# Loading of the output-projection weights and the start of the first block in the route-and-retrieve phase

A Trainium2 kernel in raw Bass, reviewed for correctness before it was run.

## The reference

~~~python
import math
import jax, jax.numpy as jnp
from jax import lax
import numpy as np
D_MODEL = 1024
BATCH = 1
SEQ = 1024
DEPTH = 1
CHUNK = 64
Q_BLOCK = 128
SB_HEADS = 8
SB_HEAD_DIM = 64
SB_WIDTH = SB_HEADS * SB_HEAD_DIM
CA_HEADS = 8
CA_HEAD_DIM = 64
CA_WIDTH = CA_HEADS * CA_HEAD_DIM
CA_LEFT_CHUNKS = 8
CA_BAND = (CA_LEFT_CHUNKS + 1) * CHUNK
CA_PAD = CA_LEFT_CHUNKS * CHUNK
REL_CLIP = 128
N_REL = 2 * REL_CLIP + 1
IN_COLS = 3 * SB_WIDTH + 3 * CA_WIDTH + 2 * D_MODEL
PEER_HEADS = 8
PEER_N_KEYS = 128
PEER_N_EXPERTS = PEER_N_KEYS * PEER_N_KEYS
PEER_QUERY_DIM = 256
PEER_HALF = PEER_QUERY_DIM // 2
PEER_TOPK = 16
PEER_TOKEN_BLOCK = 128
RMS_EPS = 1e-6
NEG_INF = -1e30
kernel_name = "hybrid_stickbreak_chunkattn_peer"
def rmsnorm(x, g):
    xf = x.astype(jnp.float32)
    y = xf * lax.rsqrt(jnp.mean(xf * xf, axis=-1, keepdims=True) + RMS_EPS)
    return (y * g.astype(jnp.float32)).astype(x.dtype)
def split_in_proj(p):
    widths = (SB_WIDTH,) * 3 + (CA_WIDTH,) * 3 + (D_MODEL, D_MODEL)
    cuts = np.cumsum(widths)[:-1].tolist()
    return jnp.split(p, cuts, axis=-1)
def stick_breaking_attention(q, k, v):
    B, S, H, Dh = q.shape
    scale = 1.0 / math.sqrt(Dh)
    kf = k.astype(jnp.float32)
    vf = v.astype(jnp.float32)
    key_pos = jnp.arange(S)
    def one_block(i):
        start = i * Q_BLOCK
        qb = lax.dynamic_slice_in_dim(q, start, Q_BLOCK, axis=1).astype(jnp.float32)
        z = jnp.einsum('bqhd,bkhd->bhqk', qb, kf) * scale
        qpos = start + jnp.arange(Q_BLOCK)
        causal = (key_pos[None, :] < qpos[:, None])[None, None]
        log_1m = jnp.where(causal, jax.nn.log_sigmoid(-z), 0.0)
        after = lax.cumsum(log_1m, axis=3, reverse=True) - log_1m
        w = jnp.where(causal, jnp.exp(jax.nn.log_sigmoid(z) + after), 0.0)
        return jnp.einsum('bhqk,bkhd->bqhd', w, vf)
    out = lax.map(one_block, jnp.arange(S // Q_BLOCK))
    return jnp.moveaxis(out, 0, 1).reshape(B, S, H, Dh)
def chunked_rel_attention(q, k, v, rel_table):
    B, S, H, Dh = q.shape
    scale = 1.0 / math.sqrt(Dh)
    kp = jnp.pad(k, ((0, 0), (CA_PAD, 0), (0, 0), (0, 0)))
    vp = jnp.pad(v, ((0, 0), (CA_PAD, 0), (0, 0), (0, 0)))
    rel = jnp.arange(CHUNK)[:, None] + CA_PAD - jnp.arange(CA_BAND)[None, :]
    bias = rel_table.astype(jnp.float32)[:, jnp.clip(rel, -REL_CLIP, REL_CLIP) + REL_CLIP]
    def one_chunk(c):
        start = c * CHUNK
        qc = lax.dynamic_slice_in_dim(q, start, CHUNK, axis=1).astype(jnp.float32)
        kb = lax.dynamic_slice_in_dim(kp, start, CA_BAND, axis=1).astype(jnp.float32)
        vb = lax.dynamic_slice_in_dim(vp, start, CA_BAND, axis=1).astype(jnp.float32)
        s = jnp.einsum('bqhd,bkhd->bhqk', qc, kb) * scale + bias[None]
        valid = (start - CA_PAD + jnp.arange(CA_BAND)) >= 0
        s = jnp.where(valid[None, None, None, :], s, NEG_INF)
        p = jax.nn.softmax(s, axis=-1)
        return jnp.einsum('bhqk,bkhd->bqhd', p, vb)
    out = lax.map(one_chunk, jnp.arange(S // CHUNK))
    return jnp.moveaxis(out, 0, 1).reshape(B, S, H, Dh)
def peer_ffn(h, w_query, sub_keys, expert_u, expert_v):
    B, S, D = h.shape
    tokens = h.reshape(B * S // PEER_TOKEN_BLOCK, PEER_TOKEN_BLOCK, D)
    keys_f = sub_keys.astype(jnp.float32)
    def one_block(xb):
        xf = xb.astype(jnp.float32)
        q = (xb @ w_query).astype(jnp.float32).reshape(PEER_TOKEN_BLOCK, PEER_HEADS, 2, PEER_HALF)
        scores = jnp.einsum('thpc,hpnc->thpn', q, keys_f)
        top_v, top_i = lax.top_k(scores, PEER_TOPK)
        cand_v = (top_v[:, :, 0, :, None] + top_v[:, :, 1, None, :]).reshape(
            PEER_TOKEN_BLOCK, PEER_HEADS, PEER_TOPK * PEER_TOPK)
        cand_i = (top_i[:, :, 0, :, None] * PEER_N_KEYS + top_i[:, :, 1, None, :]).reshape(
            PEER_TOKEN_BLOCK, PEER_HEADS, PEER_TOPK * PEER_TOPK)
        best_v, best_pos = lax.top_k(cand_v, PEER_TOPK)
        expert_idx = jnp.take_along_axis(cand_i, best_pos, axis=-1)
        g = jax.nn.softmax(best_v, axis=-1)
        u = expert_u[expert_idx].astype(jnp.float32)
        a = jax.nn.gelu(jnp.einsum('thkd,td->thk', u, xf), approximate=False)
        vsel = expert_v[expert_idx].astype(jnp.float32)
        return jnp.einsum('thk,thkd->td', g * a, vsel).astype(xb.dtype)
    out = lax.map(one_block, tokens)
    return out.reshape(B, S, D)
def setup_inputs(seed: int = 0) -> dict:
    key = jax.random.key(seed)
    ks = jax.random.split(key, 16)
    f32 = jnp.float32
    nrm = lambda k, shape, s: jax.random.normal(k, shape, f32) * s
    return {
        "x": nrm(ks[0], (BATCH, SEQ, D_MODEL), 1.0),
        "norm_mix": 1.0 + nrm(ks[1], (DEPTH, D_MODEL), 0.02),
        "w_in": nrm(ks[2], (DEPTH, D_MODEL, IN_COLS), D_MODEL ** -0.5),
        "w_sb_proj": nrm(ks[3], (DEPTH, SB_WIDTH, D_MODEL), SB_WIDTH ** -0.5),
        "w_ca_proj": nrm(ks[4], (DEPTH, CA_WIDTH, D_MODEL), CA_WIDTH ** -0.5),
        "ca_rel_bias": nrm(ks[5], (DEPTH, CA_HEADS, N_REL), 0.5),
        "w_out": nrm(ks[6], (DEPTH, D_MODEL, D_MODEL), D_MODEL ** -0.5),
        "norm_ffn": 1.0 + nrm(ks[7], (DEPTH, D_MODEL), 0.02),
        "peer_w_query": nrm(ks[8], (DEPTH, D_MODEL, PEER_HEADS * PEER_QUERY_DIM), D_MODEL ** -0.5),
        "peer_sub_keys": nrm(ks[9], (DEPTH, PEER_HEADS, 2, PEER_N_KEYS, PEER_HALF), PEER_HALF ** -0.5),
        "peer_u": nrm(ks[10], (DEPTH, PEER_N_EXPERTS, D_MODEL), D_MODEL ** -0.5),
        "peer_v": nrm(ks[11], (DEPTH, PEER_N_EXPERTS, D_MODEL), 0.5),
        "norm_final": 1.0 + nrm(ks[12], (D_MODEL,), 0.02),
    }
def reference(x, norm_mix, w_in, w_sb_proj, w_ca_proj, ca_rel_bias, w_out, norm_ffn,
              peer_w_query, peer_sub_keys, peer_u, peer_v, norm_final):
    B, S, _ = x.shape
    for layer in range(DEPTH):
        h = rmsnorm(x, norm_mix[layer])
        proj = h @ w_in[layer]
        q_sb, k_sb, v_sb, q_ca, k_ca, v_ca, gate_sb, gate_ca = split_in_proj(proj)
        sb4 = lambda t: t.reshape(B, S, SB_HEADS, SB_HEAD_DIM)
        ca4 = lambda t: t.reshape(B, S, CA_HEADS, CA_HEAD_DIM)
        o_sb = stick_breaking_attention(sb4(q_sb), sb4(k_sb), sb4(v_sb)).reshape(B, S, SB_WIDTH)
        o_ca = chunked_rel_attention(ca4(q_ca), ca4(k_ca), ca4(v_ca),
                                     ca_rel_bias[layer]).reshape(B, S, CA_WIDTH)
        br_sb = (o_sb.astype(x.dtype) @ w_sb_proj[layer]).astype(jnp.float32)
        br_ca = (o_ca.astype(x.dtype) @ w_ca_proj[layer]).astype(jnp.float32)
        merged = (jax.nn.sigmoid(gate_sb.astype(jnp.float32)) * br_sb
                  + jax.nn.sigmoid(gate_ca.astype(jnp.float32)) * br_ca)
        x = x + merged.astype(x.dtype) @ w_out[layer]
        h2 = rmsnorm(x, norm_ffn[layer])
        x = x + peer_ffn(h2, peer_w_query[layer], peer_sub_keys[layer],
                         peer_u[layer], peer_v[layer])
    return rmsnorm(x, norm_final)
_drawn_inputs = setup_inputs
def setup_inputs(seed=0):
    import zlib
    import numpy as np
    out = dict(_drawn_inputs(seed))
    spreads = {}
    factors = {}
    for name, (base, spread) in spreads.items():
        noise = np.random.default_rng([zlib.crc32(name.encode()), seed]).standard_normal(out[name].shape)
        drawn = base * np.exp(spread * noise) if base else spread * noise
        out[name] = __import__('jax').numpy.asarray(drawn.astype(out[name].dtype))
    for name, factor in factors.items():
        out[name] = (out[name] * factor).astype(out[name].dtype)
    return out
~~~

## The kernel before

This version passed the check below.

Parts that the change does not touch are left out, as marked.

~~~python
from contextlib import ExitStack
import concourse.bass as bass
from concourse import mybir
ALU = mybir.AluOpType
ACT = mybir.ActivationFunctionType
F32 = mybir.dt.float32
F32R = mybir.dt.float32r
I32 = mybir.dt.int32
U32 = mybir.dt.uint32
AX_X = mybir.AxisListType.X
P = 128
D = 1024
S = 1024
NB = S // P
NC = D // P
HD = 64
HEADS = 8
WIDTH = HEADS * HD
NCT = WIDTH // P
HALF = 512
EPS = 1e-6
MASKED = -1e30
CHUNK = 64
LOWEST = -3.0e38
BAND = 5 * P
REL = 128
NREL = 2 * REL + 1
EXT = BAND + P
PH = 8
NK = 128
NS = 2 * PH
TOPK = 16
NEXP = NK * NK
EXP_AND_LN = 6
NSEL = PH * TOPK
# ... lines 36 to 39 left out
def normalise_and_project(nc, x, norm_mix, w_in, rel_reversed, ident, h_hi, h_lo, qkT_dram, v_dram, ext_dram, bias_dram):
    XR = 4
    COLS = HALF // 2
    RAW = 3
    PER_ATT = 3 * WIDTH // COLS
    CHUNKS = 2 * PER_ATT
    UNITS = 4
    with ExitStack() as ctx:
        def sb(name, shape, dt=F32):
            return ctx.enter_context(nc.sbuf_tensor(name, shape, dt))
        def sem(name):
            return ctx.enter_context(nc.semaphore(name))
# ... lines 52 to 68 left out
        turned = ctx.enter_context(nc.psum_tensor("turned", [P, 2, NC, P], F32))
        acc = ctx.enter_context(nc.psum_tensor("proj_acc", [P, UNITS, HALF], F32))
# ... lines 71 to 179 left out
        def _(dve):
# ... lines 181 to 197 left out
            def rest_of_h(b):
                tokens = slice(b * P, (b + 1) * P)
                dve.wait_ge(h_hi_set, b + 1)
                nc.vector.tensor_tensor(h_lo[:, :, tokens], h[:, b % 2, :, :], h_hi[:, :, tokens].bitcast(F32), ALU.subtract).then_inc(h_lo_set, 1)
# ... lines 202 to 231 left out
        def _(pe):
# ... lines 233 to 239 left out
            def unit(k, u):
# ... lines 241 to 248 left out
                if n < 2:
                    cols, tokens = slice(u % 2 * P, (u % 2 + 1) * P), slice((u // 2) * HALF, (u // 2 + 1) * HALF)
                    for c in range(NC):
                        mm = split_matmul(nc, acc[:, u, :], w_hi[:, slot, c, cols], w_lo[:, slot, c, cols],
                                          h_hi[:, c, tokens], h_lo[:, c, tokens], c == 0, c == NC - 1)
                else:
                    for t in range(2):
                        tokens = slice((2 * u + t) * P, (2 * u + t + 1) * P)
                        for c in range(NC):
                            mm = split_matmul(nc, acc[:, u, t * COLS:(t + 1) * COLS], h_hi[:, c, tokens], h_lo[:, c, tokens],
# ... lines 259 to 270 left out
def stick_breaking(nc, qkT_dram, v_dram, neg_suffix_r, neg_ones, ident_r, masked_r, oT_dram, ca_qk, ca_qk_in):
    LARGE = 30.0
    SLOTS = 6
    PARTS = 3
    WSLOTS = 3
    AHEAD = 4
    STEPS = [(t, j, max(0, j - 4 * t) * P) for t in range(2) for j in range(4 * t + 3, -1, -1)]
    NSTEP = 2 * len(STEPS)
    step = [(h, *STEPS[i]) for i in range(len(STEPS)) for h in range(2)]
    LAST = [n for n, (h, t, j, c0) in enumerate(step) if j == 0]
    with ExitStack() as ctx:
        def sb(name, shape, dt=F32):
            return ctx.enter_context(nc.sbuf_tensor(name, shape, dt))
        def sem(name):
            return ctx.enter_context(nc.semaphore(name))
# ... lines 286 to 295 left out
        z = ctx.enter_context(nc.psum_tensor("sb_z", [P, SLOTS, HALF], F32))
        o = ctx.enter_context(nc.psum_tensor("sb_o", [HD, 2, HALF], F32))
# ... lines 298 to 306 left out
        PAIRS = HEADS // 2
# ... lines 308 to 350 left out
        TOTALS = adds_before(NSTEP)
        @block.tensor
        def _(pe):
            def scores(i, n):
# ... lines 355 to 358 left out
                diag = j >= 4 * t
                keys, queries = slice(j * P, (j + 1) * P), slice(t * HALF + c0, (t + 1) * HALF)
                mm = split_matmul(nc, z[:, n % SLOTS, c0:], qk[:, h, 1, 0, keys], qk[:, h, 1, 1, keys],
                                  qk[:, h, 0, 0, queries], qk[:, h, 0, 1, queries], True, True)
# ... lines 363 to 483 left out
def chunk_attention(nc, qkT_dram, v_dram, ident, bias_dram, oT_dram, qk, qk_in, w_in, wg, wg_in):
    SLOTS = 2
    ROWS = 8
    LAG = 4
    step = [(h, qb, min(qb, 4) + 1) for qb in range(NB) for h in range(2)]
    NSTEP = len(step)
    PAIRS = HEADS // 2
    with ExitStack() as ctx:
        def sb(name, shape, dt=F32):
            return ctx.enter_context(nc.sbuf_tensor(name, shape, dt))
        def sem(name):
            return ctx.enter_context(nc.semaphore(name))
# ... lines 496 to 503 left out
        s = ctx.enter_context(nc.psum_tensor("ca_s", [P, SLOTS, 2, HALF], F32))
        turned = ctx.enter_context(nc.psum_tensor("ca_turned", [P, 2 * HALF], F32))
        o = ctx.enter_context(nc.psum_tensor("ca_o", [HD, 2, HALF], F32))
# ... lines 507 to 557 left out
        def _(pe):
            def scores(i, n):
# ... lines 560 to 563 left out
                for part, (a, b) in enumerate(parts(nk)):
                    k0 = (qb - nk + 1) * P
                    queries, keys = slice(qb * P, (qb + 1) * P), slice(k0 + a, k0 + b)
                    mm = split_matmul(nc, s[:, n % SLOTS, part, 0:b - a], qk[:, h, 0, 0, queries], qk[:, h, 0, 1, queries],
                                      qk[:, h, 1, 0, keys], qk[:, h, 1, 1, keys], True, True)
# ... lines 569 to 653 left out
def gate_and_merge(nc, w_in, w_sb_proj, w_ca_proj, h_hi, h_lo, oT_dram, mT_dram, wg, wg_in):
    with ExitStack() as ctx:
        def sb(name, shape, dt=F32):
            return ctx.enter_context(nc.sbuf_tensor(name, shape, dt))
        def sem(name):
            return ctx.enter_context(nc.semaphore(name))
# ... lines 660 to 668 left out
        acc = ctx.enter_context(nc.psum_tensor("merge_acc", [P, 2, 4, HALF], F32))
# ... lines 670 to 676 left out
        PAIRS = NC // 2
# ... lines 678 to 707 left out
        def _(pe):
            def turn(i):
                for j in range(2):
                    pe.wait_ge(w_lo_set, 4 * i + 2 * j + 1)
                    for u in range(2):
                        cols = slice(u * HALF, (u + 1) * HALF)
                        n = 2 * j + u
                        pe.wait_ge(merged_set, 4 * i + n - 1 if n >= 2 else 4 * i)
                        for a in range(2):
                            for c in range(NC):
                                mm = split_matmul(nc, acc[:, u, a, :], wg_hi[:, j, a, c, :], wg_lo[:, j, a, c, :],
                                                  h_hi[:, c, cols], h_lo[:, c, cols], c == 0, c == NC - 1)
                        mm.then_inc(gates_full, 1)
                        pe.wait_ge(w_lo_set, 4 * i + 2 * j + 2)
                        for a in range(2):
                            for c in range(NCT):
                                if isinstance(i, int) and i == 0 and n == 0:
                                    pe.wait_ge(o_lo_set, a * NCT + c + 1)
                                mm = split_matmul(nc, acc[:, u, 2 + a, :], wp_hi[:, j, a, c, :], wp_lo[:, j, a, c, :],
                                                  oT_hi[:, a, c, cols], oT_lo[:, a, c, cols], c == 0, c == NCT - 1)
                        mm.then_inc(branches_full, 1)
            turn(0)
# ... lines 730 to 773 left out
                    if n == 2 and not last:
                        rest_of_w(i + 1, 0)
                    dve.wait_ge(gate_set, 4 * i + n + 1)
                    dve.wait_ge(branches_full, 4 * i + n + 1)
                    nc.vector.tensor_tensor(gate[:, u, :, :], gate[:, u, :, :], acc[:, u, 2:4, :], ALU.mult).then_inc(part_set, 1)
                    dve.wait_ge(part_set, 4 * i + n + 1)
                    dve.wait_ge(stored[u], 16 * (2 * i + n // 2))
                    nc.vector.tensor_tensor(merged[:, u, :], gate[:, u, 0, :], gate[:, u, 1, :], ALU.add).then_inc(merged_set, 1)
            rest_of_w(0, 0)
            for k in range(2 * NCT):
                o_hi = oT_hi[:, k // NCT, k % NCT, :].bitcast(F32)
                dve.wait_ge(o_hi_set, k + 1)
                nc.vector.tensor_tensor(oT_lo[:, k // NCT, k % NCT, :], o_stage[k % 3].rearrange("p a n -> p (a n)"), o_hi, ALU.subtract).then_inc(o_lo_set, 1)
            rest_of_w(0, 1)
            turn(0, False)
            with dve.Fori(1, PAIRS - 1) as i:
                turn(i, False)
            turn(PAIRS - 1, True)
def route_and_retrieve(nc, x, w_out, norm_ffn, w_query, keysT, expert_u, expert_v, norm_final, ident, mT_dram, out):
    RU = 4
    RV = 4
    SLOTS = NSEL
    QG = NS * NK // HALF
    GH = PH // QG
    GL = NS // QG
    GE = GH * TOPK
    with ExitStack() as ctx:
        def sb(name, shape, dt=F32):
            return ctx.enter_context(nc.sbuf_tensor(name, shape, dt))
        def sem(name):
            return ctx.enter_context(nc.semaphore(name))
        wo = sb("w_out_sb", [P, NC, D])
        wq = sb("w_query_sb", [P, NC, QG * HALF])
        keys = sb("keys", [P, NS, NK])
        g2 = sb("g2", [P, D])
        gf = sb("gf", [P, D])
        u_rows = sb("u_rows", [P, RU, D])
        v_rows = sb("v_rows", [P, RV, D])
        x1n, x1c = sb("x1_next", [P, D]), sb("x1_now", [P, D])
        h2n, h2c = sb("h2_next", [P, D]), sb("h2_now", [P, D])
        q = sb("query", [P, NS * NK])
        qT = sb("queryT", [P, NS, NK])
        scores = sb("scores", [P, NS, NK])
        scores2 = sb("scores2", [P, NS, NK])
        mblk = q[:, 0:D].rearrange("p (c t) -> p c t", t=P)
        h2T = scores2[:, NS - NC:, :]
        junk = scores2[:, 0:NC, :].rearrange("p a n -> p (a n)")
        cand = q[:, :].rearrange("p (h n) -> p h n", h=PH)
        cand2 = qT[:, :, :].rearrange("p (h a) n -> p h (a n)", a=2)
        hot = scores2[:, :, :].rearrange("p a (b i) -> p (a b) i", i=TOPK)
        diag = sb("diag", [P, RV, P])
        tv = sb("top_values", [P, NS, TOPK])
        ti = sb("top_index", [P, NS, TOPK], U32)
        bv = sb("best_values", [P, PH, TOPK])
        bp = sb("best_pos", [P, PH, TOPK], U32)
        bij = sb("best_ij", [P, 2, NSEL], U32)
        eij = sb("expert_ij", [P, 2, NSEL])
        iota = sb("iota", [P, TOPK])
        shifted = sb("shifted", [P, PH, TOPK])
        mass = sb("gate_mass", [P, PH])
        minv = sb("gate_inv", [P, PH])
        gate_n, gate_c = sb("gate_next", [P, NSEL]), sb("gate_now", [P, NSEL])
        idx_n, idx_c = sb("index_next", [P, NSEL], I32), sb("index_now", [P, NSEL], I32)
        dots = sb("dots", [P, NSEL])
        gel = sb("gelu", [P, NSEL])
        wts = sb("expert_wts", [P, NSEL])
        eps = sb("eps2", [P, 1])
        ss, root, rstd = sb("ss2", [P, 1]), sb("root2", [P, 1]), sb("rstd2", [P, 1])
        ssy, rooty, rstdy = sb("ssy", [P, 1]), sb("rooty", [P, 1]), sb("rstdy", [P, 1])
        front = ctx.enter_context(nc.psum_tensor("front", [P, 4, HALF], F32))
        sums = ctx.enter_context(nc.psum_tensor("sums", [P, 2, HALF], F32))
        wo_in = [sem("wo_in0"), sem("wo_in1")]
        g2_in, keys_in, gf_in, eps_set, iota_set = sem("g2_in"), sem("keys_in"), sem("gf_in"), sem("eps2_set"), sem("iota_set")
        m_in, x_in = sem("m_in"), sem("xb_in")
        wq_in = [sem(f"wq_in{i}") for i in range(QG)]
        unit_full, unit_taken = sem("unit_full"), sem("unit_taken")
        x1_set, sq_set, root_set, rstd_set, h2_set = sem("x1_set"), sem("sq2_set"), sem("root2_set"), sem("rstd2_set"), sem("h2_set")
        search = sem("search")
        shift_set, gexp_set, gate_set = sem("shift_set"), sem("gexp_set"), sem("gate_n_set")
        idx_set, idx_moved, gate_moved, now_set = sem("idx_set"), sem("idx_moved"), sem("gate_moved"), sem("now_set")
        u_in = [sem(f"u_in{i}") for i in range(RU)]
        v_in = [sem(f"v_in{i}") for i in range(RV)]
        dot_set, gel_set, wts_set, diag_set = sem("dot_set"), sem("gel_set"), sem("expert_wts_set"), sem("diag_set")
        v_free, y_set, ysq_set, yroot_set, yrstd_set, yout_set = (sem("v_free"), sem("y_set"), sem("ysq_set"), sem("yroot_set"),
                                                                  sem("yrstd_set"), sem("yout_set"))
        y_stored, search_passed, pool_passed = sem("y_stored"), sem("search_passed"), sem("pool_passed")
        x_rows = x.rearrange("a (b p) d -> (a b) p d", p=P)
        out_rows = out.rearrange("a (b p) d -> (a b) p d", p=P)
        wq_rows = w_query[0].rearrange("(c p) n -> p c n", p=P)
        def unit(u, b):
            bank = front[:, u % 4, :]
            if u < 2:
                if u == 0:
                    nc.tensor.wait_ge(m_in, 16 * b + 16)
                nc.tensor.wait_ge(unit_taken, 14 * b)
                nc.tensor.wait_ge(wo_in[u], 16)
                for c in range(NC):
                    mm = nc.tensor.matmul(bank, mblk[:, c, :], wo[:, c, u * HALF:(u + 1) * HALF], start=(c == 0), stop=(c == NC - 1))
            elif u < 4:
                nc.tensor.wait_ge(h2_set, b + 1)
                for c in range(4):
                    k = 4 * (u - 2) + c
                    mm = nc.tensor.transpose(bank[:, c * P:(c + 1) * P], h2n[:, k * P:(k + 1) * P], ident[:, :])
            elif (u - 4) % 3 == 0:
                nc.tensor.wait_ge(unit_taken, 14 * b + max(2, u - 5))
                g = (u - 4) // 3
                nc.tensor.wait_ge(wq_in[g], 16)
                for c in range(NC):
                    mm = nc.tensor.matmul(bank, h2T[:, c, :], wq[:, c, g * HALF:(g + 1) * HALF], start=(c == 0), stop=(c == NC - 1))
            else:
                nc.tensor.wait_ge(unit_taken, 14 * b + u - 2)
                for c in range(GL):
                    k = GL * ((u - 4) // 3) + c
                    if (u - 4) % 3 == 1:
                        mm = nc.tensor.transpose(bank[:, c * P:(c + 1) * P], q[:, k * P:(k + 1) * P], ident[:, :])
                    else:
                        nc.tensor.wait_ge(keys_in, 16)
                        mm = nc.tensor.matmul(bank[:, c * P:(c + 1) * P], qT[:, k, :], keys[:, k, :], start=True, stop=True)
            mm.then_inc(unit_full, 1)
        def take(u, b):
            nc.scalar.wait_ge(unit_full, 16 * b + u + 1)
            nc.scalar.wait_ge(idx_set, QG * b)
            g = (u - 4) // 3
            if u < 4:
                dst = h2T[:, 4 * (u - 2):4 * (u - 1), :]
            elif (u - 4) % 3 == 0:
                dst = q[:, g * HALF:(g + 1) * HALF]
            elif (u - 4) % 3 == 1:
                dst = qT[:, GL * g:GL * (g + 1), :]
            else:
                dst = scores[:, GL * g:GL * (g + 1), :]
            nc.scalar.activation(dst, front[:, u % 4, :], ACT.Copy).then_inc(unit_taken, 1)
        def search_norm_act(b):
            nc.scalar.wait_ge(x1_set, 2 * b + 2)
            nc.scalar.wait_ge(idx_set, QG * b - 2 if not isinstance(b, int) or b else 0)
            nc.scalar.activation(junk, x1n[:, :], ACT.Square, accum_out=ss[:, :]).then_inc(sq_set, 1)
            nc.scalar.wait_ge(sq_set, b + 1)
            nc.scalar.activation(root[:, :], ss[:, :], ACT.Sqrt, scale=1.0 / D, bias=eps[:, 0:1]).then_inc(root_set, 1)
        def search_x1(b, u):
            nc.vector.wait_ge(unit_full, 16 * b + u + 1)
            nc.vector.wait_ge(x_in, 16 * b + 16)
            cols = slice(u * HALF, (u + 1) * HALF)
            nc.vector.tensor_tensor(x1n[:, cols], front[:, u, :], x1n[:, cols], ALU.add).then_inc(x1_set, 1)
        def search_h2(b):
            nc.vector.wait_ge(root_set, b + 1)
            nc.vector.reciprocal(rstd[:, :], root[:, :]).then_inc(rstd_set, 1)
            nc.vector.wait_ge(rstd_set, b + 1)
            nc.vector.scalar_tensor_tensor(h2n[:, :], x1n[:, :], rstd[:, 0:1], g2[:, :], op0=ALU.mult, op1=ALU.mult).then_inc(h2_set, 1)
        LISTS, SUMS, PICK = 5 * GL, 5 * GL + 1, 5 * GL + 1 + 5 * GH
        NSEARCH = PICK + 10
        PIECES = 20
        def search_piece(b, g, piece):
            def after_step(n):
                nc.vector.wait_ge(search, QG * NSEARCH * b + NSEARCH * g + n)
                nc.vector.sem_inc(search_passed, 1)
            lists, heads, experts = slice(GL * g, GL * g + GL), slice(GH * g, GH * g + GH), slice(GE * g, GE * g + GE)
            if piece < 5:
                if piece == 0:
                    nc.vector.wait_ge(unit_taken, 14 * b + 5 + 3 * g)
                if piece == 2 and GL * g + GL > NS - NC:
                    nc.vector.wait_ge(unit_full, 16 * b + 14)
                if piece or g or not isinstance(b, int) or b:
                    after_step(piece * GL)
                for l in range(GL * g, GL * g + GL):
                    if piece == 0:
                        step = nc.vector.max(tv[:, l, 0:8], scores[:, l, :])
                    elif piece == 1:
                        step = nc.vector.max_index(ti[:, l, 0:8], tv[:, l, 0:8], scores[:, l, :])
                    elif piece == 2:
                        step = nc.vector.match_replace(scores2[:, l, :], tv[:, l, 0:8], scores[:, l, :], LOWEST)
                    elif piece == 3:
                        step = nc.vector.max(tv[:, l, 8:16], scores2[:, l, :])
                    else:
                        step = nc.vector.max_index(ti[:, l, 8:16], tv[:, l, 8:16], scores2[:, l, :])
                    step.then_inc(search, 1)
            elif piece == 5:
                after_step(LISTS)
                first = tv[:, lists, :][:, 0::2, :].unsqueeze(3).to_broadcast([P, GH, TOPK, TOPK])
                second = tv[:, lists, :][:, 1::2, :].unsqueeze(2).to_broadcast([P, GH, TOPK, TOPK])
                nc.vector.tensor_tensor(cand[:, heads, :].rearrange("p h (i j) -> p h i j", j=TOPK), first, second, ALU.add).then_inc(search, 1)
            elif piece < 11:
                rnd = piece - 6
                after_step(SUMS + rnd * GH)
                for h in range(GH * g, GH * g + GH):
                    if rnd == 0:
                        step = nc.vector.max(bv[:, h, 0:8], cand[:, h, :])
                    elif rnd == 1:
                        step = nc.vector.max_index(bp[:, h, 0:8], bv[:, h, 0:8], cand[:, h, :])
                    elif rnd == 2:
                        step = nc.vector.match_replace(cand2[:, h, :], bv[:, h, 0:8], cand[:, h, :], LOWEST)
                    elif rnd == 3:
                        step = nc.vector.max(bv[:, h, 8:16], cand2[:, h, :])
                    else:
                        step = nc.vector.max_index(bp[:, h, 8:16], bv[:, h, 8:16], cand2[:, h, :])
                    step.then_inc(search, 1)
            elif piece == 11:
                after_step(PICK)
                flat = bp[:, heads, :].rearrange("p h k -> p (h k)")
                nc.vector.tensor_single_scalar(bij[:, 0, experts], flat, 4, ALU.logical_shift_right).then_inc(search, 1)
                nc.vector.tensor_single_scalar(bij[:, 1, experts], flat, TOPK - 1, ALU.bitwise_and).then_inc(search, 1)
                nc.vector.tensor_tensor(shifted[:, heads, :], bv[:, heads, :], bv[:, heads, 0:1].to_broadcast([P, GH, TOPK]), ALU.subtract).then_inc(shift_set, 1)
            elif piece < 18:
                side, part = (piece - 12) // 3, (piece - 12) % 3
                after_step(PICK + 2 + piece - 12)
                rows = hot[:, experts, :]
                if part == 0:
                    pos = bij[:, side, experts].unsqueeze(2).to_broadcast([P, GE, TOPK])
                    nc.vector.tensor_tensor(rows, pos, iota[:, :].unsqueeze(1).to_broadcast([P, GE, TOPK]), ALU.is_equal).then_inc(search, 1)
                elif part == 1:
                    rows4 = rows.rearrange("p (h k) i -> p h k i", h=GH)
                    key = ti[:, lists, :][:, side::2, :].unsqueeze(2).to_broadcast([P, GH, TOPK, TOPK])
                    nc.vector.tensor_tensor(rows4, rows4, key, ALU.mult).then_inc(search, 1)
                else:
                    nc.vector.tensor_reduce(eij[:, side, experts], rows, AX_X, ALU.add).then_inc(search, 1)
            elif piece == 18:
                after_step(PICK + 8)
                nc.vector.wait_ge(idx_moved, QG * (b - 1) + g + 1 if not isinstance(b, int) or b else 0)
                nc.vector.scalar_tensor_tensor(idx_n[:, experts], eij[:, 0, experts], float(NK), eij[:, 1, experts],
                                               op0=ALU.mult, op1=ALU.add).then_inc(idx_set, 1)
                nc.vector.wait_ge(gexp_set, QG * b + g + 1)
                nc.vector.tensor_reduce(mass[:, heads], shifted[:, heads, :], AX_X, ALU.add).then_inc(search, 1)
                after_step(PICK + 9)
                nc.vector.reciprocal(minv[:, heads], mass[:, heads]).then_inc(search, 1)
            else:
                after_step(PICK + 10)
                nc.vector.tensor_tensor(gate_n[:, experts].rearrange("p (h k) -> p h k", h=GH), shifted[:, heads, :],
                                        minv[:, heads].unsqueeze(2).to_broadcast([P, GH, TOPK]), ALU.mult).then_inc(gate_set, 1)
        def search_exp(b, g):
            heads = slice(GH * g, GH * g + GH)
            nc.scalar.wait_ge(shift_set, QG * b + g + 1)
            nc.scalar.activation(shifted[:, heads, :], shifted[:, heads, :], ACT.Exp).then_inc(gexp_set, 1)
        UNIT_AT = [4, 12, 20, 22, 24, 30, 32, 36, 42, 44, 48, 54, 56, 60, 66, 68]
        GROUP_AT = [34, 55, 76, 97]
        def unit_at(s):
            return UNIT_AT.index(s) if s in UNIT_AT else None
        def search_dve(s, b):
            if s in (UNIT_AT[0] + 2, UNIT_AT[1] + 2):
                search_x1(b, 0 if s < UNIT_AT[1] else 1)
            if s == UNIT_AT[1] + 3:
                search_h2(b)
            for g in range(QG):
                if GROUP_AT[g] <= s < GROUP_AT[g] + PIECES:
                    search_piece(b, g, s - GROUP_AT[g])
        def search_act(s, b):
            if s == UNIT_AT[1] + 2:
                search_norm_act(b)
            u = unit_at(s - 1) if s else None
            if u is not None and u >= 2:
                take(u, b)
            for g in range(QG):
                if s == GROUP_AT[g] + 14:
                    search_exp(b, g)
        def late_dve(s):
            for k in (2 * s, 2 * s + 1):
                if k < 2 * PIECES:
                    search_piece(0, 2 + k // PIECES, k % PIECES)
        def late_act(s):
            for g in range(2):
                if s == (g * PIECES + 12) // 2:
                    search_exp(0, 2 + g)
        block = ctx.enter_context(nc.Block())
        @block.sync
        def _(sp):
            def search_block(b):
                sp.wait_ge(unit_full, 16 * b)
                sp.wait_ge(idx_set, QG * b - 2 if not isinstance(b, int) else 0)
                sp.dma_start(mblk, mT_dram.rearrange("(c p) t -> p c t", p=P)[:, :, bass.ds(b * P, P)]).then_inc(m_in, 16)
                sp.wait_ge(now_set, 2 * b)
                sp.dma_start(x1n[:, :], x_rows[bass.ds(b, 1)][0]).then_inc(x_in, 16)
            for a in range(2):
                sp.dma_start(wo[:, :, a * HALF:(a + 1) * HALF], w_out[0].rearrange("(c p) n -> p c n", p=P)[:, :, a * HALF:(a + 1) * HALF]).then_inc(wo_in[a], 16)
                if a == 0:
                    search_block(0)
            sp.dma_start(g2[:, :], norm_ffn.to_broadcast([P, D])).then_inc(g2_in, 16)
            for g in range(QG):
                sp.dma_start(wq[:, :, g * HALF:(g + 1) * HALF], wq_rows[:, :, g * HALF:(g + 1) * HALF]).then_inc(wq_in[g], 16)
            sp.dma_start(keys[:, :, :], keysT).then_inc(keys_in, 16)
            sp.dma_start(gf[:, :], norm_final.rearrange("(a d) -> a d", a=1).to_broadcast([P, D])).then_inc(gf_in, 16)
            with sp.Fori(1, NB) as b:
                search_block(b)
        @block.gpsimd
        def _(pool):
            nc.gpsimd.iota(iota[:, :], [[1, TOPK]], base=0, channel_multiplier=0,
                           allow_small_or_imprecise_dtypes=True).then_inc(iota_set, 1)
            def gather_u(index, col, n, b):
                if b is not None:
                    pool.wait_ge(dot_set, SLOTS * b + n - RU + 1)
                    pool.sem_inc(pool_passed, 1)
                elif n >= RU:
                    pool.wait_ge(dot_set, n - RU + 1)
                pool.indirect_dma_start(u_rows[:, n % RU, :], None, expert_u[0], bass.IndirectOffsetOnAxis(index[:, col:col + 1], 0)).then_inc(u_in[n % RU], 16)
            def gather_v(n, b):
                pool.wait_ge(v_free, SLOTS * b + n + 1)
                pool.sem_inc(pool_passed, 1)
                pool.indirect_dma_start(v_rows[:, n % RV, :], None, expert_v[0], bass.IndirectOffsetOnAxis(idx_c[:, n:n + 1], 0)).then_inc(v_in[n % RV], 16)
            def retrieve(b, last):
                def move_indices(g):
                    if not isinstance(b, int) or b:
                        for n in range(RU):
                            pool.wait_ge(u_in[n], 16 * (SLOTS // RU) * (b - 1) + 16 * (GE // RU) * (g + 1))
                        for n in range(RV):
                            pool.wait_ge(v_in[n], 16 * (SLOTS // RV) * (b - 1) + 16 * (GE // RV) * (g + 1))
                    pool.wait_ge(idx_set, QG * b + g + 1)
                    pool.sem_inc(pool_passed, 1)
                    experts = slice(GE * g, GE * g + GE)
                    nc.gpsimd.tensor_copy(idx_c[:, experts], idx_n[:, experts]).then_inc(idx_moved, 1)
                    pool.wait_ge(idx_moved, QG * b + g + 1)
                    pool.sem_inc(pool_passed, 1)
                for s in range(SLOTS):
                    for g in range(QG):
                        if s == max(0, GE * g - TOPK):
                            move_indices(g)
                    if s + TOPK < SLOTS:
                        gather_u(idx_c, s + TOPK, s + TOPK, b)
                    elif not last:
                        if s + TOPK == SLOTS:
                            pool.wait_ge(idx_set, QG * (b + 1) + 1)
                        gather_u(idx_n, s + TOPK - SLOTS, s + TOPK, b)
                    gather_v(s, b)
            pool.wait_ge(idx_set, 1)
            for n in range(TOPK):
                gather_u(idx_n, n, n, None)
            retrieve(0, False)
            with pool.Fori(1, NB - 1) as b:
                retrieve(b, False)
            retrieve(NB - 1, True)
        @block.tensor
        def _(pe):
            pe.sem_inc(v_free, RV)
            for u in range(16):
                unit(u, 0)
            def retrieve(b, last):
                for s in range(SLOTS):
                    if s == 0:
                        pe.wait_ge(y_set, b)
                    pe.wait_ge(diag_set, SLOTS * b + s + 1)
                    pe.wait_ge(v_in[s % RV], 16 * (SLOTS // RV) * b + 16 * (s // RV + 1))
                    for a in range(2):
                        mm = nc.tensor.matmul(sums[:, a, :], diag[:, s % RV, :], v_rows[:, s % RV, a * HALF:(a + 1) * HALF],
                                              start=(s == 0), stop=(s == SLOTS - 1))
                    mm.then_inc(v_free, 1)
                    if not last and unit_at(s) is not None:
                        unit(unit_at(s), b + 1)
            retrieve(0, False)
            with pe.Fori(1, NB - 1) as b:
                retrieve(b, False)
            retrieve(NB - 1, True)
        @block.scalar
        def _(act):
            act.wait_ge(eps_set, 1)
            search_norm_act(0)
            for u in range(2, 16):
                take(u, 0)
                if u == 9:
                    search_exp(0, 0)
            def gelu(h, b):
                act.wait_ge(dot_set, SLOTS * b + TOPK * h + TOPK)
                hs = slice((h % PH) * TOPK, (h % PH) * TOPK + TOPK)
                nc.scalar.activation(gel[:, hs], dots[:, hs], ACT.Gelu).then_inc(gel_set, 1)
            def finish(b):
                act.wait_ge(y_set, b + 1)
                act.wait_ge(idx_set, min(QG * (b + 2), QG * NB) if isinstance(b, int) else QG * (b + 2))
                nc.scalar.activation(junk, x1c[:, :], ACT.Square, accum_out=ssy[:, :]).then_inc(ysq_set, 1)
                act.wait_ge(ysq_set, b + 1)
                nc.scalar.activation(rooty[:, :], ssy[:, :], ACT.Sqrt, scale=1.0 / D, bias=eps[:, 0:1]).then_inc(yroot_set, 1)
                act.wait_ge(yout_set, b + 1)
                act.dma_start(out_rows[bass.ds(b, 1)][0] if not isinstance(b, int) else out_rows[b], x1c[:, :]).then_inc(y_stored, 16)
            def retrieve(b, last):
# ... lines 1142 to 1161 left out
        def _(dve):
# ... lines 1163 to 1175 left out
            def weigh(h, gate, b):
                dve.wait_ge(gel_set, PH * b + h + 1)
                hs = slice((h % PH) * TOPK, (h % PH) * TOPK + TOPK)
                if h:
                    dve.wait_ge(diag_set, SLOTS * b + TOPK * (h - PH + 1) if h >= PH else SLOTS * b)
                nc.vector.tensor_tensor(wts[:, hs], gel[:, hs], gate[:, hs], ALU.mult).then_inc(wts_set, 1)
            def retrieve(b, last):
# ... lines 1183 to 1185 left out
                for s in range(SLOTS):
                    for g in range(QG):
                        if s == max(0, GE * g - 2):
                            dve.wait_ge(wts_set, PH * b + max(1, 2 * g))
                            dve.wait_ge(gate_set, QG * b + g + 1)
                            experts = slice(GE * g, GE * g + GE)
                            nc.vector.tensor_copy(gate_c[:, experts], gate_n[:, experts]).then_inc(gate_moved, 1)
                    if s == 1:
# ... lines 1194 to 1229 left out
def constants(nc, ident, neg_suffix, neg_ones, masked, ident_r, neg_suffix_r, masked_r):
    with ExitStack() as ctx:
        filled = ctx.enter_context(nc.semaphore("filled"))
        rounded = ctx.enter_context(nc.semaphore("rounded"))
# ... lines 1234 to 1254 left out
def program(nc, x, norm_mix, w_in, w_sb_proj, w_ca_proj, rel_reversed, w_out, norm_ffn, w_query, keysT,
            expert_u, expert_v, norm_final, out):
    def dram(name, shape):
        return nc.dram_tensor(name, shape, F32, kind="Internal").ap()
# ... lines 1259 to 1264 left out
    with ExitStack() as ctx:
        ident, neg_suffix, neg_ones, masked = (ctx.enter_context(nc.sbuf_tensor(n, [P, P], F32))
                                               for n in ("ident", "neg_suffix", "neg_ones", "masked"))
        ident_r, neg_suffix_r, masked_r = (ctx.enter_context(nc.sbuf_tensor(n, [P, P], F32R))
                                           for n in ("ident_r", "neg_suffix_r", "masked_r"))
        constants(nc, ident, neg_suffix, neg_ones, masked, ident_r, neg_suffix_r, masked_r)
        ca_qk_in = [ctx.enter_context(nc.semaphore(f"ca_qk_in{h}")) for h in range(2)]
        wg_in = ctx.enter_context(nc.semaphore("gate_w_in"))
        with nc.sbuf_tensor("h_hi", [P, NC, S], F32R) as h_hi, nc.sbuf_tensor("h_lo", [P, NC, S], F32R) as h_lo:
            normalise_and_project(nc, x, norm_mix, w_in, rel_reversed, ident, h_hi, h_lo, qkT_dram, v_dram, ext_dram, bias_dram)
            with nc.sbuf_tensor("w_gate", [P, 2, NC, P], F32) as wg:
                with nc.sbuf_tensor("ca_qk", [HD, 2, 2, 2, S], F32R) as ca_qk:
                    stick_breaking(nc, qkT_dram, v_dram, neg_suffix_r, neg_ones, ident_r, masked_r, oT_dram, ca_qk, ca_qk_in)
                    chunk_attention(nc, qkT_dram, v_dram, ident, bias_dram, oT_dram, ca_qk, ca_qk_in, w_in, wg, wg_in)
                gate_and_merge(nc, w_in, w_sb_proj, w_ca_proj, h_hi, h_lo, oT_dram, mT_dram, wg, wg_in)
        route_and_retrieve(nc, x, w_out, norm_ffn, w_query, keysT, expert_u, expert_v, norm_final, ident, mT_dram, out)
_INS = ["x", "norm_mix", "w_in", "w_sb_proj", "w_ca_proj", "ca_rel_bias", "w_out", "norm_ffn", "peer_w_query",
        "peer_sub_keys", "peer_u", "peer_v", "norm_final"]
def kernel(**inputs):
# ... lines 1284 to 1288 left out
    for name in _INS:
# ... lines 1290 to 1296 left out
        args.append(nc.dram_tensor(f"in_{name}", a.shape, mybir.dt.from_np(a.dtype), kind="ExternalInput").ap())
    args.append(nc.dram_tensor("out_y", (1, S, D), F32, kind="ExternalOutput").ap())
# ... lines 1299 to 1301 left out
~~~

## The change

The output-projection weights are loaded in four pieces rather than two, each covering half of the contraction rows for one half of the columns. The tensor engine can then begin the first four matmuls of a unit as soon as the first piece is in, and waits for the second piece only at the middle of the contraction. The first block's activations and residual rows are issued ahead of the weights, because they are small and needed at once.

~~~diff
--- before.py
+++ after.py
@@ -865,10 +865,11 @@
             if u < 2:
                 if u == 0:
                     nc.tensor.wait_ge(m_in, 16 * b + 16)
                 nc.tensor.wait_ge(unit_taken, 14 * b)
-                nc.tensor.wait_ge(wo_in[u], 16)
                 for c in range(NC):
+                    if c % (NC // 2) == 0:
+                        nc.tensor.wait_ge(wo_in[u], 32 if c else 16)
                     mm = nc.tensor.matmul(bank, mblk[:, c, :], wo[:, c, u * HALF:(u + 1) * HALF], start=(c == 0), stop=(c == NC - 1))
             elif u < 4:
                 nc.tensor.wait_ge(h2_set, b + 1)
                 for c in range(4):
@@ -1039,12 +1040,13 @@
                 sp.wait_ge(idx_set, QG * b - 2 if not isinstance(b, int) else 0)
                 sp.dma_start(mblk, mT_dram.rearrange("(c p) t -> p c t", p=P)[:, :, bass.ds(b * P, P)]).then_inc(m_in, 16)
                 sp.wait_ge(now_set, 2 * b)
                 sp.dma_start(x1n[:, :], x_rows[bass.ds(b, 1)][0]).then_inc(x_in, 16)
+            search_block(0)
             for a in range(2):
-                sp.dma_start(wo[:, :, a * HALF:(a + 1) * HALF], w_out[0].rearrange("(c p) n -> p c n", p=P)[:, :, a * HALF:(a + 1) * HALF]).then_inc(wo_in[a], 16)
-                if a == 0:
-                    search_block(0)
+                for half in range(2):
+                    rows, cols = slice(half * NC // 2, (half + 1) * NC // 2), slice(a * HALF, (a + 1) * HALF)
+                    sp.dma_start(wo[:, rows, cols], w_out[0].rearrange("(c p) n -> p c n", p=P)[:, rows, cols]).then_inc(wo_in[a], 16)
             sp.dma_start(g2[:, :], norm_ffn.to_broadcast([P, D])).then_inc(g2_in, 16)
             for g in range(QG):
                 sp.dma_start(wq[:, :, g * HALF:(g + 1) * HALF], wq_rows[:, :, g * HALF:(g + 1) * HALF]).then_inc(wq_in[g], 16)
             sp.dma_start(keys[:, :, :], keysT).then_inc(keys_in, 16)
~~~

## The check

The check is the build for the chip, then a run in the instruction-level simulator with its race detector on. The run must end, and the outputs must be finite and agree with the reference within bounds. The ways it can end:

A. it passes
B. a data race: two accesses to the same memory (SBUF, PSUM or DRAM) that nothing orders, a PSUM bank conflict among them
C. a semaphore race: a wait that different increments can meet, or an increment or clear that is not ordered with a wait and can change what the wait sees
D. deadlock or hang: instructions wait on each other for ever, whether the build finds the cycle, the simulator stops, or the run times out
E. NaN or inf turns up in an output or on the way
F. wrong values: finite, but they differ from the reference by more than the check allows
G. a read of memory that was never written or still holds another tile's data, or an access out of bounds
H. the build refuses the kernel: no space, an operand or instruction that the hardware rules do not allow, or a check of the builder such as low-precision accumulation
I. the chip stops the program with an error

## The review, before the run

**Semaphore counts on `wo_in`.** For each column half `a`, SP now issues two DMAs that both end in `.then_inc(wo_in[a], 16)`. Both come from one queue, and no wait stands between them. PE waits with `nc.tensor.wait_ge(wo_in[u], 32 if c else 16)` at `c == 0` and `c == 4`.

The wait for 32 is sound, since 32 is the total and means both pieces have landed. The wait for 16 is not tied to one DMA. Each piece is a `[128, 4, 512]` fp32 transfer of 1 MiB spread over 16 DMA engines, and each engine adds 1 when its own share lands. A value of 16 can be 16+0, but it can also be 12 from rows 0–3 and 4 from rows 4–7.

The Trainium skill's DMA page, "DMA: Bandwidth & Descriptors", describes this case. Completion is not FIFO per issuing engine, so two DMAs in flight on one semaphore can satisfy an intermediate wait before the earlier one has fully landed. Issue order on SP therefore does not rescue the wait.

If the wait passes early, the matmuls for `c` = 0–3 read `wo[:, c, ...]` on partitions whose bytes are still on their way. Nothing else orders those reads. `m_in` covers only `mblk`, and `unit_taken >= 14 * b` is zero for block 0.

**What the rest of the code does.** Loads from one queue that are consumed separately have their own semaphores: `wq_in` has one per group, and the old `wo_in` had one per piece. `u_in` and `v_in` have one per slot, and a slot is refilled only after `dot_set` or `v_free` shows it was consumed. `m_in` and `x_in` are shared over blocks. Their next DMA is held back by `unit_full` and `now_set`, so only one is in flight at a time. The new `wo_in` is the only visible semaphore with two outstanding DMAs and a wait at a value below their sum.

**Later blocks.** `unit(u, b + 1)` repeats the waits for 16 and 32 inside the loop. Both thresholds are constants already reached in block 0, so the later trips neither hang nor add a hazard.

**Moved `search_block(0)`.** For `b = 0` its waits are `unit_full >= 0`, `idx_set >= 0` and `now_set >= 0`, all met at once. It writes `mblk` (the first half of `q`) and `x1n`. ScalarE first writes `q` at unit 4, after units 0 and 1 have read `mblk`. Moving it ahead of the weight loads takes no ordering away.

**Shapes and coverage.** With `NC = 8`, `half * NC // 2` gives rows 0:4 and 4:8, and `cols` gives 0:512 and 512:1024. The four pieces tile `wo` exactly, without overlap. Source and destination slices match as `[128, 4, 512]`.

**Accumulation and PSUM.** `start` at `c == 0` and `stop` at `c == 7` are unchanged. A PE wait in the middle of the group is harmless: no other matmul enters the bank, and readers wait on `unit_full`, which is raised only after the last matmul. Bank reuse through `unit_taken` is as before.

**Deadlock.** None of the four weight loads waits on PE, so `wo_in[0]` and `wo_in[1]` both reach 32.

**Numerics.** The order and operands of the products are unchanged. Wrong values or NaN could come only from an early read, and the race detector should object to the ambiguous wait before that shows.

**Least trusted place:** the wait for 16 on `wo_in[u]` at `c == 0`, with two unordered 16-count DMAs feeding that semaphore. Separate semaphores per piece would close it. The remaining chance of a pass is that the detector accepts DMAs of one queue as ordered.

Chances: A 13%, B 8%, C 73%, D 1%, E 1%, F 1%, G 2%, H 1%, I 0%.

Forecast: C.

## The result

The version failed with a semaphore race.

~~~text
SemaphoreRace: PE (I-11159) waits for semaphore $192 wo_in0 >= 16, which can be met by SP (I-6847) (incremented it to 16) and also by SP (I-6848) (incremented it to 32): on hardware the wait may pass after either.
~~~

## The repair

A later version passed the same check. Against the failing version:

~~~diff
--- before.py
+++ after.py
@@ -836,19 +836,19 @@
         idx_n, idx_c = sb("index_next", [P, NSEL], I32), sb("index_now", [P, NSEL], I32)
         dots = sb("dots", [P, NSEL])
         gel = sb("gelu", [P, NSEL])
         wts = sb("expert_wts", [P, NSEL])
         eps = sb("eps2", [P, 1])
         ss, root, rstd = sb("ss2", [P, 1]), sb("root2", [P, 1]), sb("rstd2", [P, 1])
         ssy, rooty, rstdy = sb("ssy", [P, 1]), sb("rooty", [P, 1]), sb("rstdy", [P, 1])
         front = ctx.enter_context(nc.psum_tensor("front", [P, 4, HALF], F32))
         sums = ctx.enter_context(nc.psum_tensor("sums", [P, 2, HALF], F32))
-        wo_in = [sem("wo_in0"), sem("wo_in1")]
+        wo_in = [sem(f"wo_in{i}") for i in range(4)]
         g2_in, keys_in, gf_in, eps_set, iota_set = sem("g2_in"), sem("keys_in"), sem("gf_in"), sem("eps2_set"), sem("iota_set")
         m_in, x_in = sem("m_in"), sem("xb_in")
         wq_in = [sem(f"wq_in{i}") for i in range(QG)]
         unit_full, unit_taken = sem("unit_full"), sem("unit_taken")
         x1_set, sq_set, root_set, rstd_set, h2_set = sem("x1_set"), sem("sq2_set"), sem("root2_set"), sem("rstd2_set"), sem("h2_set")
         search = sem("search")
         shift_set, gexp_set, gate_set = sem("shift_set"), sem("gexp_set"), sem("gate_n_set")
         idx_set, idx_moved, gate_moved, now_set = sem("idx_set"), sem("idx_moved"), sem("gate_moved"), sem("now_set")
         u_in = [sem(f"u_in{i}") for i in range(RU)]
@@ -862,19 +862,19 @@
         wq_rows = w_query[0].rearrange("(c p) n -> p c n", p=P)
         def unit(u, b):
             bank = front[:, u % 4, :]
             if u < 2:
                 if u == 0:
                     nc.tensor.wait_ge(m_in, 16 * b + 16)
                 nc.tensor.wait_ge(unit_taken, 14 * b)
                 for c in range(NC):
                     if c % (NC // 2) == 0:
-                        nc.tensor.wait_ge(wo_in[u], 32 if c else 16)
+                        nc.tensor.wait_ge(wo_in[2 * u + (c > 0)], 16)
                     mm = nc.tensor.matmul(bank, mblk[:, c, :], wo[:, c, u * HALF:(u + 1) * HALF], start=(c == 0), stop=(c == NC - 1))
             elif u < 4:
                 nc.tensor.wait_ge(h2_set, b + 1)
                 for c in range(4):
                     k = 4 * (u - 2) + c
                     mm = nc.tensor.transpose(bank[:, c * P:(c + 1) * P], h2n[:, k * P:(k + 1) * P], ident[:, :])
             elif (u - 4) % 3 == 0:
                 nc.tensor.wait_ge(unit_taken, 14 * b + max(2, u - 5))
                 g = (u - 4) // 3
@@ -1039,19 +1039,19 @@
                 sp.wait_ge(unit_full, 16 * b)
                 sp.wait_ge(idx_set, QG * b - 2 if not isinstance(b, int) else 0)
                 sp.dma_start(mblk, mT_dram.rearrange("(c p) t -> p c t", p=P)[:, :, bass.ds(b * P, P)]).then_inc(m_in, 16)
                 sp.wait_ge(now_set, 2 * b)
                 sp.dma_start(x1n[:, :], x_rows[bass.ds(b, 1)][0]).then_inc(x_in, 16)
             search_block(0)
             for a in range(2):
                 for half in range(2):
                     rows, cols = slice(half * NC // 2, (half + 1) * NC // 2), slice(a * HALF, (a + 1) * HALF)
-                    sp.dma_start(wo[:, rows, cols], w_out[0].rearrange("(c p) n -> p c n", p=P)[:, rows, cols]).then_inc(wo_in[a], 16)
+                    sp.dma_start(wo[:, rows, cols], w_out[0].rearrange("(c p) n -> p c n", p=P)[:, rows, cols]).then_inc(wo_in[2 * a + half], 16)
             sp.dma_start(g2[:, :], norm_ffn.to_broadcast([P, D])).then_inc(g2_in, 16)
             for g in range(QG):
                 sp.dma_start(wq[:, :, g * HALF:(g + 1) * HALF], wq_rows[:, :, g * HALF:(g + 1) * HALF]).then_inc(wq_in[g], 16)
             sp.dma_start(keys[:, :, :], keysT).then_inc(keys_in, 16)
             sp.dma_start(gf[:, :], norm_final.rearrange("(a d) -> a d", a=1).to_broadcast([P, D])).then_inc(gf_in, 16)
             with sp.Fori(1, NB) as b:
                 search_block(b)
         @block.gpsimd
         def _(pool):
~~~

## Which parts matter

Each of these was run through the same check:

- only the part of the repair at lines 845 to 845 (from `wo_in = [sem("wo_in0"), sem("wo_in1")]`) of the failing version: failed with a semaphore race, as before
- only the part of the repair at lines 871 to 871 (from `nc.tensor.wait_ge(wo_in[u], 32 if c else 16)`) of the failing version: was refused by the build ("IndexError: list index out of range /   line 1282, in program: route_and_retrieve(nc, x, w_out, norm_ffn, w_query, keysT, expert_u, expert_v, norm_final, ident, mT_dram, out) /   line 1102, in route_and_retrieve: @block.tensor")
- only the part of the repair at lines 1048 to 1048 (from `sp.dma_start(wo[:, rows, cols], w_out[0].rearrange("(c p) n -> p c n",`) of the failing version: was refused by the build ("IndexError: list index out of range /   line 1301, in kernel: program(nc, *args) /   line 1282, in program: route_and_retrieve(nc, x, w_out, norm_ffn, w_query, keysT, expert_u, expert_v, norm_final, ident, mT_dram, out)")
- the repair without its part at lines 845 to 845 (from `wo_in = [sem("wo_in0"), sem("wo_in1")]`) of the failing version: was refused by the build ("IndexError: list index out of range /   line 1301, in kernel: program(nc, *args) /   line 1282, in program: route_and_retrieve(nc, x, w_out, norm_ffn, w_query, keysT, expert_u, expert_v, norm_final, ident, mT_dram, out)")
- the repair without its part at lines 871 to 871 (from `nc.tensor.wait_ge(wo_in[u], 32 if c else 16)`) of the failing version: deadlocked ("DeadlockException: Deadlock detected! / simulate(): machine quiescent with 21 timeline(s) still parked — deadlock: /   core 0 I-11164: parked on DeviceAcquire { device: Engine { engine: PE, component: WAIT_STAGE }, role: OTHER, parts: DeviceParts { mask: 65535, mode: 0 } }")
- the repair without its part at lines 1048 to 1048 (from `sp.dma_start(wo[:, rows, cols], w_out[0].rearrange("(c p) n -> p c n",`) of the failing version: failed with a semaphore race, as before

## Why

**The fault.** The change split each column half of `w_out` into two DMAs but left both on one semaphore:

`sp.dma_start(wo[:, rows, cols], ...).then_inc(wo_in[a], 16)`

For `a = 0` the loop over `half` issues two such DMAs with no wait between them. In issue order the first takes `wo_in0` from 0 to 16 and the second from 16 to 32. The tool names them as SP (I-6847), "incremented it to 16", and SP (I-6848), "incremented it to 32".

PE waits with `nc.tensor.wait_ge(wo_in[u], 32 if c else 16)`. At `u = 0`, `c == 0` the threshold is 16, which lies below the total of 32. The matmuls for `c` = 0–3 read `wo[:, 0:4, 0:512]`, so the wait is meant to stand for the first DMA. A semaphore holds only a count. Each DMA adds its 16 in parts as its engines finish, so 12 from the first and 4 from the second also make 16.

That is the reported race: one wait, two increments that can meet it. The wait for 32 at `c == 4` is sound, because 32 is everything the semaphore ever receives. `wo_in[1]` has the same pattern; the message names only `wo_in0`.

**What cures it.** The repair gives every piece its own semaphore, in three coupled edits:

- The list grows to four: `wo_in = [sem(f"wo_in{i}") for i in range(4)]`.
- SP increments `wo_in[2 * a + half]`, one DMA each.
- PE waits for `wo_in[2 * u + (c > 0)]` to reach 16.

Now 16 is the total of each semaphore, so a wait for 16 means that this piece has landed. This is a cure and does not merely silence the check: the wait again implies the data it guards.

**What the part runs decide.** All three edits are needed.

- The longer list alone: the same kind of race, since the code still uses `wo_in[0]` and `wo_in[1]` twice each.
- The PE edit alone, the SP edit alone, or both without the longer list: "IndexError: list index out of range". Index 2 arises at `u = 1` on PE or at `a = 1` on SP, and the list has two entries.
- The repair without the SP edit: a semaphore race, since `wo_in[0]` still takes two DMAs. By the indices, `wo_in[2]` would then never be incremented, but the race is what was reported.
- The repair without the PE edit: a deadlock. SP, in code order, adds 16 once to each of the four semaphores. PE passes `wo_in[0] >= 16` at `c == 0`, runs four matmuls, then at `c == 4` waits for `wo_in[0] >= 32`. No increment of `wo_in[0]` remains. The tool text shows a parked PE instruction; the count is read from the code.

**What has nothing to do with it.** The passing version keeps the early `search_block(0)`, the split into four pieces, the slices `rows` and `cols`, and the wait in the middle of the accumulation.

**Not settled.** No run shows a matmul actually reading late bytes, nor any time saved by the split. Waiting for 32 already at `c == 0` would also remove the ambiguity by the arithmetic, at the cost of the early start (not run).

## On a chip

The fault could do harm on a chip: the wait can pass on a mixed count, and the first four matmuls could then read parts of `wo` that have not landed, which would give a wrong projection for the first block. The Trainium skill's page "DMA: Bandwidth & Descriptors" reports stale data measured on trn2 when two DMAs in flight share a semaphore. This kernel itself was not run on a chip.

## The review in hindsight

The review was right in letter, line and mechanism. The deciding step was "The wait for 16 is not tied to one DMA", backed by the example of 12 from one piece and 4 from the other. It did not let issue order on SP count as completion order.

Comparing `wo_in` with the other DMA semaphores helped as well. It separated `m_in` and `x_in`, which are reused but have one DMA in flight at a time, from `wo_in`, which has two outstanding DMAs and a wait below their sum.

The proposed cure, "Separate semaphores per piece would close it", is what the passing version does. No real flaw stands out. The 8% left on a data race would have covered the same early read being reported at the memory instead of at the wait.

## What to carry to other kernels

When a DMA is split into pieces, count for each semaphore how many DMAs can be in flight at once and compare every wait with the count it reaches once all of them have landed. A wait that DMAs in flight can meet below that count identifies no particular piece, even when all pieces are issued in order from one queue. Give each separately awaited piece its own semaphore, or wait for the full sum. Change the declaration, the increments and the waits together: here partial edits ended in a race, a build error or a deadlock.
